# A change to a kernel

A Trainium2 kernel in raw Bass. Each change is traced through the code before it is run; then its result is given, and at the end why.

## The inputs

From the reference program:

~~~python
D_MODEL = 1024
BATCH = 1
SEQ = 1024
DEPTH = 1
DEC_BATCH = 8
DEC_SEQ = 1
PAST_LEN = 1024
PAGE_SIZE = 128
HEAD_DIM = 64
N_HEADS = 8
N_KV_HEADS = 2
GQA_GROUP = N_HEADS // N_KV_HEADS
WINDOW = 128
D_ATTN = N_HEADS * HEAD_DIM
D_KV = N_KV_HEADS * HEAD_DIM
D_LRU = 256
N_LRU_BLOCKS = 4
LRU_BLOCK = D_LRU // N_LRU_BLOCKS
LRU_CONV = 4
LRU_C = 8.0
D_SC = 256
SC_CONV = 3
D_MIX = D_ATTN + D_LRU + D_SC
D_IN = D_ATTN + 2 * D_KV + 2 * D_LRU + 3 * D_SC
D_FF = 2816
FFN_CONV = 3
EPS = 1e-6
kernel_name = "hymba_style_swa_rglru_shortconv_decoder_step"
_drawn_inputs = setup_inputs
def setup_inputs(seed: int = 0) -> dict:
    key = jax.random.key(seed)
    ks = jax.random.split(key, 32)
    nrm = jax.random.normal
    f32 = jnp.float32
    win = min(WINDOW, PAST_LEN)
    u = jax.random.uniform(ks[20], (DEPTH, D_LRU), f32, 0.9, 0.999)
    s = u ** (1.0 / LRU_C)
    lam = jnp.log(s) - jnp.log1p(-s)
    return {
        "x_prompt": nrm(ks[0], (BATCH, SEQ, D_MODEL), f32),
        "x_sample": nrm(ks[1], (DEC_BATCH, DEC_SEQ, D_MODEL), f32),
        "cache_k": nrm(ks[2], (DEPTH, DEC_BATCH, win, N_KV_HEADS, HEAD_DIM), f32),
        "cache_v": nrm(ks[3], (DEPTH, DEC_BATCH, win, N_KV_HEADS, HEAD_DIM), f32),
        "state_rglru": 0.5 * nrm(ks[4], (DEPTH, DEC_BATCH, D_LRU), f32),
        "state_lru_conv": 0.5 * nrm(ks[5], (DEPTH, DEC_BATCH, LRU_CONV - 1, D_LRU), f32),
        "state_sconv": 0.5 * nrm(ks[6], (DEPTH, DEC_BATCH, SC_CONV - 1, D_SC), f32),
        "state_ffn_conv": 0.5 * nrm(ks[7], (DEPTH, DEC_BATCH, FFN_CONV - 1, 2 * D_FF), f32),
        "g_mix": 1.0 + 0.02 * nrm(ks[8], (DEPTH, D_MODEL), f32),
        "w_in": nrm(ks[9], (DEPTH, D_MODEL, D_IN), f32) * D_MODEL ** -0.5,
        "sinks": 0.5 * nrm(ks[10], (DEPTH, N_HEADS), f32),
        "lru_conv_w": nrm(ks[11], (DEPTH, LRU_CONV, D_LRU), f32) * LRU_CONV ** -0.5,
        "lru_conv_b": 0.01 * nrm(ks[12], (DEPTH, D_LRU), f32),
        "lru_wa": nrm(ks[13], (DEPTH, N_LRU_BLOCKS, LRU_BLOCK, LRU_BLOCK), f32) * LRU_BLOCK ** -0.5,
        "lru_ba": 0.01 * nrm(ks[14], (DEPTH, D_LRU), f32),
        "lru_wi": nrm(ks[15], (DEPTH, N_LRU_BLOCKS, LRU_BLOCK, LRU_BLOCK), f32) * LRU_BLOCK ** -0.5,
        "lru_bi": 0.01 * nrm(ks[16], (DEPTH, D_LRU), f32),
        "lru_lambda": lam,
        "sc_conv_w": nrm(ks[17], (DEPTH, SC_CONV, D_SC), f32) * SC_CONV ** -0.5,
        "g_out": 1.0 + 0.02 * nrm(ks[18], (DEPTH, D_MIX), f32),
        "w_out": nrm(ks[19], (DEPTH, D_MIX, D_MODEL), f32) * D_MIX ** -0.5,
        "g_ffn": 1.0 + 0.02 * nrm(ks[21], (DEPTH, D_MODEL), f32),
        "w_up": nrm(ks[22], (DEPTH, D_MODEL, 2 * D_FF), f32) * D_MODEL ** -0.5,
        "ffn_conv_w": nrm(ks[23], (DEPTH, FFN_CONV, 2 * D_FF), f32) * FFN_CONV ** -0.5,
        "w_down": nrm(ks[24], (DEPTH, D_FF, D_MODEL), f32) * D_FF ** -0.5,
        "g_final": 1.0 + 0.02 * nrm(ks[25], (D_MODEL,), f32),
    }
def setup_inputs(seed=0):
    import zlib
    import numpy as np
    out = dict(_drawn_inputs(seed))
    spreads = {}
    factors = {'sinks': 8.0,
     'lru_ba': 8.0,
     'lru_bi': 8.0,
     'g_out': 29.919,
     'g_final': 21.907,
     'g_ffn': 7.19}
    for name, (base, spread) in spreads.items():
        noise = np.random.default_rng([zlib.crc32(name.encode()), seed]).standard_normal(out[name].shape)
        drawn = base * np.exp(spread * noise) if base else spread * noise
        out[name] = __import__('jax').numpy.asarray(drawn.astype(out[name].dtype))
    for name, factor in factors.items():
        out[name] = (out[name] * factor).astype(out[name].dtype)
    return out
~~~

## The kernel

This version passes the check below. Parts that the changes do not touch are left out, as marked.

~~~python
from contextlib import ExitStack
import numpy as np
import concourse.bass as bass
from concourse import mybir
F32 = mybir.dt.float32
F32R = mybir.dt.float32r
ALU = mybir.AluOpType
ACT = mybir.ActivationFunctionType
P = 128
D = 1024
KD = D // P
SEQ = 1024
NS = 8
T = SEQ + NS
NT = 3
TW = T // NT
LAST = TW - NS
HD = 64
G = 2
HG = 4
WIN = 128
NB = SEQ // WIN
FF = 2816
NF = FF // P
# ... lines 25 to 27 left out
MASKED = -1e30
C_LRU = 8.0
# ... lines 30 to 36 stand in the diff
LAST_SLOT0 = DOWN_SLOT0 + 2 * DOWNS
N_SLOTS = LAST_SLOT0 + 2
# ... lines 39 to 46 stand in the diff
Z_BLOCK = (0, 6, 7, 8, 9, 1, 2, 3, 4, 5, 10, 11, 13, 14, 12, 15)
FIRST_JOBS = tuple((s, t) for t in range(NT) for s in range(2))
FILL_JOB0 = NT * SC_SLOTS[0]
SB_JOB0 = NT * SB_SLOT0
X_SPLITS = NT * KD
OUT_JOB0 = NT * Z_SLOTS
UNITS = NB * G
FILLS = NT * 6 * KD // UNITS
FIRST_FILLS = 4
# ... lines 56 to 59 left out
FIN_GROUPS = [(t, g) for t in range(NT) for g in ((range(4), range(4, 8)) if t < NT - 1 else (range(4), range(4, 6), range(6, 7), range(7, 8)))]
FIN_POOL = KD - 2
FIN_ADDED = [(t, m) for t, g in FIN_GROUPS for m in g[1:]]
assert T % NT == 0 and TW % 2 == 0 and TW >= 256 and DOWN_SLOT0 % 4 == FFN_SLOT0 % 4 == 0
def pe_tasks():
    after, order = {}, []
    def put(place, name, reader):
        after.setdefault(place, []).append(name)
        order.append((name, reader))
# ... lines 69 to 83 left out
    put(OUT_JOB0, ("pv", UNITS - 2), "V")
    put(OUT_JOB0, ("norm", "A", 1), "A")
# ... lines 86 to 92 stand in the diff
SIDE = [name for name, _ in ORDER if name[0] == "sample" or name in (("norm", "A", 0), ("norm", "C", 0), ("norm", "A", 1))]
MAIN = [name for name, _ in ORDER if name not in SIDE]
SQ_STEPS = (("x", 0), ("x", 1), ("x", 2), ("B", 0), ("A", 0), ("C", 0), ("A", 1), ("C", 1), ("A", 2), ("C", 2))
def last_job(s):
    if s < 2:
        return FIRST_JOBS.index((s, NT - 1))
    if s < SB_SLOT0:
# ... lines 100 to 121 stand in the diff
    "p1": ("a11", "b11", "A", True), "p2": ("a12", "b21", "A", False),
    "p6": ("S2", "D2", "B", True), "p7": ("S3", "D3", "B", False), "p4": ("a22", "D4", "B", False),
    "p5": ("S1", "D1", "C", True), "p3": ("S4", "b22", "C", False),
# ... lines 125 to 152 stand in the diff
    return s + 1 if s < FFN_SLOT0 else s - 2 * NF + 1
def block_of(s):
# ... lines 155 to 161 stand in the diff
        return base + c if g == 0 else base + 4 + 6 * (g - 1) + (0, 1, 4, 5)[c]
    q = s - DOWN_SLOT0
# ... lines 164 to 185 left out
def build(nc, dram, outs):
    ctx = ExitStack()
    with ctx:
        def sb(name, shape, dt=F32):
            return ctx.enter_context(nc.sbuf_tensor(name, shape, dt))
        def sem(name):
            return ctx.enter_context(nc.semaphore(name))
        x_sb = sb("x_sb", [P, KD, T])
# ... lines 194 to 221 left out
        x2_sum = [att[:, o * TW:(o + 1) * TW] for o in (6, 0, 1)]
        x2_sq = [att[:, (7 + b) * TW:(8 + b) * TW] for b in range(2)]
# ... lines 224 to 278 left out
        PADC = SEQ + 2 + 3 * NS
        YC = PADC - 2
# ... lines 281 to 292 left out
        pad_g, tmp_g, tmp_u, y_g, y_u = scratch(PADC), scratch(YC), scratch(YC), scratch(T), scratch(T)
        pad_u = sb("pad_u", [P, PADC])[:, :]
        raw_view = [r[:, :] for r in raw] + [att[:, 3 * TW:3 * TW + KD * P]]
# ... lines 296 to 298 left out
        part_sum = [s_flat[:, i * HALF * P:(i + 1) * HALF * P] for i in range(len(SUMS))]
        stage = [s_flat[:, o:o + 2 * TW].rearrange("p (c t) -> p c t", c=2) for o in (0, 2 * TW)]
        act_d = nc.dram_tensor("act_d", [STORED, P, T], F32)
        x2_d = nc.dram_tensor("x2_d", [P, KD, T], F32)
        part_hi = {p: split_hi[e // 2][:, (e % 2) * HALF * P:(e % 2 + 1) * HALF * P] for e, p in enumerate(PART_HOME)}
        part_lo = {p: split_lo[e // 2][:, (e % 2) * HALF * P:(e % 2 + 1) * HALF * P] for e, p in enumerate(PART_HOME)}
        low, high = slice(0, HALF), slice(HALF, KD)
# ... lines 306 to 312 stand in the diff
            f"D{d + 2}": hx_lo[:, d * HALF:(d + 1) * HALF, :] for d in range(3)}
        x_f = {p: x_sb[:, k, t] for p, (k, t) in x_made.items()}
        psum = ctx.enter_context(nc.psum_tensor("psum", [P, 8 * 512], F32))
        job_ps = [psum[:, 512 * b:512 * b + TW] for b in range(3)]
        fin_ps = [psum[:, 512 * b:512 * b + TW] for b in FIN_BANK]
        bank = {c: psum[:, 512 * b:512 * b + TW] for c, b in BANK.items()}
# ... lines 319 to 325 left out
        raw_landed = [sem(f"raw_landed{r}") for r in range(RAW + 1)]
# ... lines 327 to 336 left out
        x2_sq_ready, x2_added = sem("x2_sq_ready"), sem("x2_added")
        x2_stored = [sem(f"x2_stored{t}") for t in range(NT)]
        x2_back = [sem(f"x2_back{t}") for t in range(NT)]
        x_part_made, x_hi_ready, x_ready = sem("x_part_made"), sem("x_hi_ready"), sem("x_ready")
        part_sum_ready, part_hi_ready, part_lo_ready = sem("part_sum_ready"), sem("part_hi_ready"), sem("part_lo_ready")
        product_done, read_by_act, read_by_dve = sem("product_done"), sem("read_by_act"), sem("read_by_dve")
        carried, state_out, tap_done, conv_done = sem("carried"), sem("state_out"), sem("tap_done"), sem("conv_done")
        w_hi_ready, w_lo_ready = sem("w_hi_ready"), sem("w_lo_ready")
        w0_landed, w0_hi_half, w0_lo_half = sem("w0_landed"), sem("w0_hi_half"), sem("w0_lo_half")
        h_hi_ready, h_ready = sem("h_hi_ready"), sem("h_ready")
        job_done, job_read = sem("job_done"), sem("job_read")
# ... lines 348 to 368 left out
        def tile(t):
            return slice(t * TW, (t + 1) * TW)
# ... lines 371 to 374 left out
        def f32(ap):
            return ap.bitcast(F32)
        block = ctx.enter_context(nc.Block())
        @block.sync
        def _(sp):
            w_dram = dram["w"]
            def load_slot(s):
                u, q = s - FFN_SLOT0, s - DOWN_SLOT0
                if RAW <= s < FFN_SLOT0 + RAW or q >= 4:
                    before = s - (RAW if s < DOWN_SLOT0 else 4)
                    sp.wait_ge(w_hi_ready, split_at(before))
                    sp.wait_ge(w_lo_ready, split_at(before))
# ... lines 387 to 393 stand in the diff
                sp.dma_start(act_d[n], act_f[0]).then_inc(act_stored, 16)
            def load_act(i):
# ... lines 396 to 402 stand in the diff
            for p in range(4):
                k = slice(2 * p, 2 * p + 2)
                if p < 2:
                    n = slice(p * KD * P // 2, (p + 1) * KD * P // 2)
                    sp.dma_start(raw[0][:, n], w_dram[Z_BLOCK[0]][:, n]).then_inc((w0_landed, raw_landed[0])[p], 16)
                sp.dma_start(x_sb[:, k, tile(0)], dram["x"][:, k, tile(0)]).then_inc(x0_landed[p], 16)
# ... lines 409 to 484 left out
        def _(pool):
# ... lines 486 to 498 left out
            def lo(s):
                pool.wait_ge(w_hi_ready, split_at(s))
                nc.gpsimd.tensor_tensor(split_lo[split_of(s)][:, :], raw_view[raw_of(s)],
                                        f32(split_hi[split_of(s)][:, :]), ALU.subtract).then_inc(w_lo_ready, 1)
            pool.wait_ge(h_ready, X_SPLITS)
            pool.wait_ge(w_lo_ready, 2)
# ... lines 505 to 508 left out
                                         base=0, pattern=[[1, WIN]], channel_multiplier=-1))
# ... lines 510 to 550 stand in the diff
                        pool.wait_ge(conv_done, 2 * (n - 1) + (2, 1)[c])
                        pool.wait_ge(state_out, 2 * (n - 1) + c + 1)
                    st = ffn_st[:, 16 * (2 * n + c):16 * (2 * n + c + 1)].rearrange("p (b k) -> p b k", b=NS)
                    nc.gpsimd.tensor_copy(samples(pad)[:, :, 0:2], st).then_inc(carried, 1)
                for c, pad in ((0, pad_g), (1, pad_u)):
                    pool.wait_ge(carried, 2 * n + c + 1)
                    pool.wait_ge(read_by_act, act_read(n, ("g", "u")[c]))
# ... lines 558 to 562 left out
            for t in range(NT - 1):
                ms = KD if t < NT - 2 else FIN_POOL
# ... lines 565 to 571 left out
        def _(act):
            link = Link(act, a_link)
            def hi(s):
                act.wait_ge(raw_landed[raw_of(s)], landed_at(s))
                q = s - DOWN_SLOT0
                before = split_before(s)
                if s < FFN_SLOT0 and before is not None:
                    act.wait_ge(job_done, last_job(before) + 1)
                elif 0 <= q < 4:
                    act.wait_ge(product_done, max(part_used(NF - 1, p) for p in PART_HOME[2 * q:2 * q + 2]))
                elif q >= 4:
                    act.wait_ge(half_done, before - DOWN_SLOT0 + 1)
                nc.scalar.activation(split_hi[split_of(s)][:, :], raw_view[raw_of(s)], ACT.Copy).then_inc(w_hi_ready, 1)
# ... lines 585 to 612 left out
            root(("norm", "x", 0), rstd[:, tile(0)], D)
# ... lines 614 to 616 left out
            root(("norm", "x", 1), rstd[:, tile(1)], D)
            root(("norm", "x", 2), rstd[:, tile(2)], D)
# ... lines 619 to 657 left out
                root(("norm", "B", t), rstd_b[:, tile(t)], 2 * P)
# ... lines 659 to 686 left out
            def square_c(t):
                act.wait_ge(job_read, SB_JOB0 + 2 * t + 2)
                if t:
                    act.wait_ge(task_done, done_at(("pv", UNITS - 1)))
                    act.wait_ge(task_done, done_at(("norm", "C", t - 1)))
                square(zb[:, 8:10, tile(t)], sq_c if t else sq_c0)
            def merged_c(t):
                act.wait_ge(cm_ready, t + 1)
                for k in range(2):
# ... lines 696 to 724 stand in the diff
                else:
                    block, half_ = divmod(("a11", "a12", "a21", "a22").index(name), 2)
                    s = FFN_SLOT0 + 2 * n + block
                    act.wait_ge(raw_landed[raw_of(s)], landed_at(s))
                    src = raw_view[raw_of(s)][:, half_ * HALF * P:(half_ + 1) * HALF * P]
                nc.scalar.activation(part_hi[name], src, ACT.Copy).then_inc(part_hi_ready, 1)
# ... lines 731 to 756 left out
            hi(OUT_SLOT0 + 2)
            root(("norm", "A", 1), rstd_a[1], HG * P)
# ... lines 759 to 766 stand in the diff
                if o == 4:
# ... lines 768 to 780 left out
                if o == 12:
                    root(("norm", "X", 0), rstd[:, tile(0)], D)
                if o == 17:
# ... lines 784 to 810 stand in the diff
                    act.wait_ge(conv_done, 2 * (n - 1) + (2, 1)[c])
                    act.wait_ge(state_out, 2 * (n - 1) + c + 1)
                pad, src = (pad_g, pad_u)[c], bank["EF"[c]]
                nc.scalar.activation(pad[:, 2 + 2 * TW:2 + SEQ], src[:, 0:LAST], ACT.Copy)
# ... lines 815 to 821 stand in the diff
                k = 3 * (2 * n + c)
                nc.scalar.activation((tmp_g, tmp_u)[c], (pad_g, pad_u)[c][:, 0:YC], ACT.Copy,
                                     scale=ffn_cw[:, k:k + 1]).then_inc(tap_done, 1)
            def silu(n):
                act.wait_ge(conv_done, 2 * n + 2)
                nc.scalar.activation(y_g, y_g, ACT.Silu).then_inc(silu_done, 1)
            def split_act(i):
                e = ENTRIES[i % len(ENTRIES)]
                act.wait_ge(act_landed[i % 2], 16 * (i // 2 + 1))
                if i < len(ENTRIES):
                    act.wait_ge(product_done, product_at(NF - 1, "p1" if i < 2 else "p2"))
                else:
                    act.wait_ge(half_done, 2 * (i - len(ENTRIES)) + 2)
# ... lines 835 to 858 stand in the diff
                    part(n + 1, "a11")
# ... lines 860 to 924 left out
        def _(dve):
# ... lines 926 to 936 left out
            def w_lo_ffn(s):
                dve.wait_ge(w_hi_ready, split_at(s))
                V.tensor_tensor(split_lo[split_of(s)][:, :], raw_view[raw_of(s)], f32(split_hi[split_of(s)][:, :]),
                                ALU.subtract).then_inc(w_lo_ready, 1)
# ... lines 941 to 971 left out
            reciprocal(("norm", "x", 0), rstd[:, tile(0)])
# ... lines 973 to 978 left out
            reciprocal(("norm", "x", 1), rstd[:, tile(1)])
            evac(2, k_sb)
            evac(3, x_pad[:, 3:])
            reciprocal(("norm", "x", 2), rstd[:, tile(2)])
# ... lines 983 to 1131 left out
                    reciprocal(("norm", "B", j - 28), rstd_b[:, tile(j - 28)])
# ... lines 1133 to 1210 left out
            def c_lo(t):
                dve.wait_ge(cm_ready, t + 1)
                dve.wait_ge(h_hi_ready, X_SPLITS + 2 * t + 2)
                for k in range(2):
                    ins = V.tensor_tensor(h_lo[:, 6 + k, tile(t)], c_out[k][:, tile(t)],
# ... lines 1216 to 1227 stand in the diff
                for k in ks:
                    ins = V.scalar_tensor_tensor(out=x_sb[:, k, tile(t)], in0=x_sb[:, k, tile(t)], scalar=gain_ffn[:, k:k + 1],
                                                 in1=rstd[:, tile(t)], op0=ALU.mult, op1=ALU.mult)
                ins.then_inc(x_part_made, 1)
            def x_diff(name, a, b, op):
                dve.wait_ge(x_part_made, X_MADE.index(name))
                V.tensor_tensor(x_f[name], x_f[a], x_f[b], op).then_inc(x_part_made, 1)
            def x_part_lo(name):
# ... lines 1236 to 1242 stand in the diff
                                ALU.add).then_inc(job_read, 1)
            for i in range(UNITS):
# ... lines 1245 to 1248 left out
                    reciprocal(("norm", "B", NT - 1), rstd_b[:, tile(NT - 1)])
# ... lines 1250 to 1284 left out
            sq_tree("A", 1, HG, sq_a01)
            w_lo_ffn(OUT_SLOT0 + 1)
# ... lines 1287 to 1303 stand in the diff
                if o < 2:
                    att_evac(UNITS - 2 + o)
# ... lines 1306 to 1334 left out
                    reciprocal(("norm", "X", 0), rstd[:, tile(0)])
                if o == 13:
# ... lines 1337 to 1361 stand in the diff
            def part_add(n, name):
                a, b = {"S1": ("a21", "a22"), "S2": ("a11", "S1"), "S3": ("a11", "a21"), "S4": ("a12", "S2")}[name]
                if name == "S1":
                    for s in (FFN_SLOT0 + 2 * n, FFN_SLOT0 + 2 * n + 1):
                        dve.wait_ge(raw_landed[raw_of(s)], landed_at(s))
                if b in SUMS:
                    dve.wait_ge(part_sum_ready, sum_at(n, b))
                right = part_sum[SUMS.index(b)] if b in SUMS else raw_part(n, b)
                V.tensor_tensor(part_sum[SUMS.index(name)], raw_part(n, a), right, ALU.add).then_inc(part_sum_ready, 1)
            def part_rest(n, name):
                dve.wait_ge(part_hi_ready, part_at(n, name))
                whole = part_sum[SUMS.index(name)] if name in SUMS else raw_part(n, name)
                V.tensor_tensor(part_lo[name], whole, f32(part_hi[name]), ALU.subtract).then_inc(part_lo_ready, 1)
            def read_v2(n):
                dve.wait_ge(product_done, product_at(n, "p6"))
                dve.wait_ge(read_by_act, act_read(n, "V1"))
                V.tensor_tensor(v2, v1, bank["B"], ALU.subtract).then_inc(read_by_dve, 1)
            def read_v3(n):
                dve.wait_ge(product_done, product_at(n, "p7"))
                V.tensor_tensor(v3, bank["B"], v1, ALU.subtract).then_inc(read_by_dve, 1)
            def read_c22(n):
                dve.wait_ge(product_done, product_at(n, "p5"))
                dve.wait_ge(read_by_dve, dve_read(n, "V3"))
                V.tensor_tensor(pad_u[:, 2 + TW:2 + 2 * TW], v3, bank["C"], ALU.subtract).then_inc(read_by_dve, 1)
            def read_c21(n):
                dve.wait_ge(product_done, product_at(n, "p4"))
                V.tensor_tensor(pad_u[:, 2:2 + TW], bank["B"], v1, ALU.subtract).then_inc(read_by_dve, 1)
            def read_c12(n):
                dve.wait_ge(product_done, product_at(n, "p3"))
                dve.wait_ge(read_by_dve, dve_read(n, "V2"))
                V.tensor_tensor(pad_g[:, 2 + TW:2 + 2 * TW], bank["C"], v2, ALU.add).then_inc(read_by_dve, 1)
            def tap_1(n, c):
                dve.wait_ge(tap_done, 2 * n + (2, 1)[c])
                pad, tmp, k = (pad_g, pad_u)[c], (tmp_g, tmp_u)[c], 3 * (2 * n + c) + 1
                link(V.scalar_tensor_tensor(out=tmp, in0=pad[:, 1:1 + YC], scalar=ffn_cw[:, k:k + 1], in1=tmp,
                                            op0=ALU.mult, op1=ALU.add))
            def tap_2(n, c):
                pad, tmp, y, k = (pad_g, pad_u)[c], (tmp_g, tmp_u)[c], (y_g, y_u)[c], 3 * (2 * n + c) + 2
# ... lines 1400 to 1410 left out
            def act_rest(i):
                e = ENTRIES[i % len(ENTRIES)]
                dve.wait_ge(act_hi_ready, i + 1)
                V.tensor_tensor(h_lo[:, e:e + 2, tile(0)], stage[i % 2], f32(h_hi[:, e:e + 2, tile(0)]), ALU.subtract).then_inc(act_split, 1)
            def last_rest(c):
                dve.wait_ge(last_hi_ready, c + 1)
                V.tensor_tensor(h_lo[:, 4 + c, :], act_f[c], f32(h_hi[:, 4 + c, :]), ALU.subtract).then_inc(last_split, 1)
            def down_evac(n):
                t, m = divmod(n % (NT * KD), KD)
                dve.wait_ge(down_done, n + 1)
                if n < NT * KD:
# ... lines 1422 to 1452 stand in the diff
                    part_add(n + 1, "S1")
                    part_rest(n + 1, "a11")
# ... lines 1455 to 1530 left out
        def _(pe):
# ... lines 1532 to 1594 left out
            def task(name):
                same = SIDE if name in SIDE else MAIN
                n = same.index(name)
                if n:
                    before = same[n - 1]
                    if name == ("pv", 0):
                        pe.wait_ge(read_v, read_at(("sample", 0)))
                    pe.wait_ge(read_a if ORDER[TASK[before]][1] == "A" else read_v, read_at(before))
                out_ps = side_ps if name in SIDE else task_ps
                kind = name[0]
                if kind == "norm":
                    _, which, t = name
                    if which == "X":
                        pe.wait_ge(x2_added, (KD - 1) * (t + 1))
                        total = x2_sum[t]
                    else:
                        pe.wait_ge(sq_sum_ready, SQ_STEPS.index((which, 0 if which == "B" else t)) + 1)
                        total = {"x": sq_x[t][:, 0, :], "B": sq_b[:, 0, tile(t)], "A": (sq_a if t > 1 else sq_a01)[:, 0, :],
                                 "C": (sq_c if t else sq_c0)[:, 0, :]}[which]
                    ins = mm(out_ps[:, 0:TW], ones[:, :], total, start=True, stop=True)
                if kind == "v":
                    for b in range(4):
                        n = 4 * name[1] + b
                        ins = nc.tensor.transpose(task_ps[:, b * P:(b + 1) * P], vT[:, n * WIN:(n + 1) * WIN], ident[:, :])
                if kind == "pv":
                    u = name[1]
                    n = u // 2
                    pe.wait_ge(probs_t_ready, u + 1)
                    blocks = [1] if n == 0 else [0, 1]
                    for b in blocks:
                        for g in range(G):
                            ins = mm(task_ps[g * HD:(g + 1) * HD, 0:2 * WIN], v_tok[:, n - 1 + b, g * HD:(g + 1) * HD],
                                     probs_t[:, b, 2 * g * WIN:2 * (g + 1) * WIN], start=(b == blocks[0]), stop=(b == 1))
                if kind == "sample":
                    sample(name[1]).then_inc(task_done, 1)
                    return
                ins.then_inc(task_done, 1)
# ... lines 1632 to 1686 left out
            for i in range(UNITS):
# ... lines 1688 to 1692 left out
                lo = FIRST_FILLS if i == 0 or early else 0
# ... lines 1694 to 1702 left out
                for name in AFTER.get(("late", i), []):
# ... lines 1704 to 1710 stand in the diff
                if j == 2:
                    pe.wait_ge(read_a, read_at(("norm", "A", 1)))
                if m == 0:
                    pe.wait_ge(h_ready, X_SPLITS + 2 * t + 1)
# ... lines 1715 to 1717 left out
                for k in range(KD):
                    if m == 0 and k == 6:
                        pe.wait_ge(h_ready, X_SPLITS + 2 * t + 2)
                    wh, wl = wslot(s, k)
                    xh, xl = xs(k)
# ... lines 1723 to 1725 left out
                ins.then_inc(job_done, 1)
                for name in AFTER.get(J, []):
# ... lines 1728 to 1746 stand in the diff
                    for p, (a, b) in enumerate(((wh, xh), (wh, xl), (wl, xh))):
                        ins = mm(bank[to], a, b, start=(fresh and k == p == 0),
                                 stop=(k == HALF - 1 and p == 2), skip_group_check=True)
                ins.then_inc(product_done, 1)
            def down_pair(i):
# ... lines 1752 to 1754 left out
                for m in range(KD):
# ... lines 1756 to 1765 left out
                    for kk in range(2):
                        wh, wl = wslot(s, kk * 4 + m % 4)
                        xh, xl = h_hi[:, e + kk, tile(0)], h_lo[:, e + kk, tile(0)]
# ... lines 1769 to 1773 left out
                        ins.then_inc(down_done, 1)
# ... lines 1775 to 1786 stand in the diff
                t, m = divmod(n, KD)
                g = fin_group(t, m)
                ms = FIN_GROUPS[g][1]
                if m != ms[-1]:
                    return
                if len(ms) > 1:
                    pe.wait_ge(fin_added, FIN_ADDED.index((t, m)) + 1)
# ... lines 1794 to 1828 left out
    cols = np.arange(2048)
# ... lines 1830 to 1883 left out
~~~

## The check

Each version is built for the chip and then run in the instruction-level simulator with its race detector on. The run must end, and the outputs must be finite and agree with the reference within bounds. A version can fail by a data race, a semaphore race, a deadlock, NaN or inf, wrong values, a read of memory that it has not written, or a refusal by the build. The simulator fills memory that was never written with NaN and refuses most reads of bytes that still belong to an earlier tile.

## Change 1, to the kernel above

~~~diff
--- before.py
+++ after.py
@@ -30,7 +30,8 @@
 RAW, SPLIT = 3, 2
 Z_SLOTS = 16
 OUT_SLOT0 = Z_SLOTS
-FFN_SLOT0 = OUT_SLOT0 + NT * KD
+OUT_SLOTS = 2 * KD
+FFN_SLOT0 = OUT_SLOT0 + OUT_SLOTS
 DOWN_PAIRS = NG - 1
 DOWNS = NT * DOWN_PAIRS
 DOWN_SLOT0 = FFN_SLOT0 + 2 * NF
@@ -39,8 +40,8 @@
 DOWN_BANK = (1, 2, 7, 3, 6, 4, 0, 5)
 FIN_BANK = (3, 6, 4, 5)
 FIN_FREE = (4, 5, 6, 8)
-POOL_SLOT0 = OUT_SLOT0 + 12
 HALF = KD // 2
+SPLIT_OUT = {1: 4, 2: 5, 3: 6, 4: 7, 9: 8, 10: 9, 11: 10, 12: 11, 17: 12, 18: 13, 19: 14, 20: 15}
 ENTRIES = (0, 2, 6)
 STORED = 2 * DOWN_PAIRS
 K_SLOT, LX_SLOTS, LG_SLOTS, V_SLOT, Q_SLOT0, SC_SLOTS, SU_SLOTS, SB_SLOT0 = 0, (1, 3), (2, 4), 5, 6, (10, 12), (11, 13), 14
@@ -86,7 +87,7 @@
     put(OUT_JOB0 + 1, ("pv", UNITS - 1), "V")
     for o, name in ((3, "C1"), (5, "A2"), (8, "C2"), (11, "X0"), (16, "X1")):
         put(OUT_JOB0 + o, ("norm", name[0], int(name[1])), "A")
-    put(("first", "p1"), ("norm", "X", 2), "A")
+    put(("first", "c12"), ("norm", "X", 2), "A")
     return after, order
 AFTER, ORDER = pe_tasks()
 TASK = {name: n for n, (name, _) in enumerate(ORDER)}
@@ -100,22 +101,28 @@
         return NT * (s + 1) - 1
     if s < Z_SLOTS:
         return OUT_JOB0 - 2 + s - SB_SLOT0
-    return OUT_JOB0 + s - OUT_SLOT0
+    return OUT_JOB0 + max(o for o in range(NT * KD) if out_slot(o) == s)
+def out_block(o):
+    t, i = divmod(o, KD)
+    return KD - 1 - i if t == 1 else i
+def out_slot(o):
+    t, i = divmod(o, KD)
+    return OUT_SLOT0 + (i, KD - 1 - i if i < HALF else KD + i - HALF, 3 * HALF - 1 - i if i < HALF else KD + i)[t]
 def split_of(s):
     if s in (SPLIT, SPLIT + 1):
         return s
     if s in (SB_SLOT0, SB_SLOT0 + 1):
         return 2 + s - SB_SLOT0
-    if OUT_SLOT0 <= s < FFN_SLOT0 - 4:
-        return (1, 0, 2, 3)[(s - OUT_SLOT0) % 4]
-    if FFN_SLOT0 - 4 <= s < FFN_SLOT0:
-        return (s - OUT_SLOT0) % 4
+    if OUT_SLOT0 <= s < FFN_SLOT0:
+        return (1, 0, 2, 3, 1, 0, 2, 3, 3, 2, 0, 1, 1, 0, 2, 3)[s - OUT_SLOT0]
     if s >= FFN_SLOT0:
         return s % 4
     return s % SPLIT
 def split_before(s):
     return max((r for r in range(s) if split_of(r) == split_of(s)), default=None)
 PARTS = ("a11", "S2", "a12", "S3", "S1", "a21", "a22", "S4")
+FIRST_PARTS = ("a12", "a11", "a21", "a22")
+SECOND_PARTS = ("S2", "S3", "S1", "S4", "a11", "a12", "a21", "a22")
 PART_HOME = ("a11", "S2", "a12", "S3", "S1", "a21", "a22", "S4")
 SUMS = ("S1", "S2", "S3", "S4")
 PRODUCTS = {
@@ -125,28 +132,41 @@
     "g1": ("a11", "t2a", "E", True), "g2": ("a12", "t2b", "E", False),
     "u1": ("a21", "t2a", "F", True), "u2": ("a22", "t2b", "F", False),
 }
-BANK = {"A": 3, "B": 4, "C": 5, "E": 6, "F": 0}
-FIRST_ORDER = ("p1", "p6", "p5", "p2", "p7", "p4", "g1", "g2", "u1", "u2", "p3")
+FIRST_PRODUCTS = {
+    "c12": (("a11", "b12"), ("a12", "b22"), "C"), "c22": (("a21", "b12"), ("a22", "b22"), "D"),
+    "c11": (("a11", "b11"), ("a12", "b21"), "A"), "c21": (("a21", "b11"), ("a22", "b21"), "B"),
+    "g2": (("a11", "t2a"), ("a12", "t2b"), "E"), "u2": (("a21", "t2a"), ("a22", "t2b"), "F"),
+}
+BANK = {"A": 3, "B": 4, "C": 5, "D": 1, "E": 6, "F": 0}
+FIRST_ORDER = ("c12", "c22", "c11", "c21", "g2", "u2")
 UP_ORDER = ("p1", "g1", "p6", "p2", "g2", "p7", "p5", "u1", "p4", "u2", "p3")
-FIRST_PARTS = ("a11", "S2", "S1", "a12", "S3", "a22", "a21", "S4")
-X_PARTS = ("b11", "b21", "b22", "D1", "D2", "D3", "D4", "t2a", "t2b")
-X_MADE = ("b11", "b21", "b12", "D1", "b22", "D3", "D2", "D4", "t2a", "t2b")
+X_PARTS = ("b11", "b21", "b12", "b22", "D2", "D3", "t2a", "t2b", "D4", "D1")
+X_MADE = ("b11", "b21", "b12", "b22", "D1", "D3", "D2", "D4", "t2a", "t2b")
+FIRST_READS = ("c22", "c21", "c12", "c11", "g", "u")
 ACT_READS = ("V1", "c11", "g", "u")
 DVE_READS = ("V2", "V3", "c22", "c21", "c12")
 def product_at(n, name):
-    return len(UP_ORDER) * n + (UP_ORDER if n else FIRST_ORDER).index(name) + 1
+    if n == 0:
+        return FIRST_ORDER.index(name) + 1
+    return len(FIRST_ORDER) + len(UP_ORDER) * (n - 1) + UP_ORDER.index(name) + 1
+def parts_by(n):
+    return len(FIRST_PARTS) + len(PARTS) * n
 def part_at(n, name):
-    return len(PARTS) * n + (PARTS if n else FIRST_PARTS).index(name) + 1
+    if n == 0:
+        return FIRST_PARTS.index(name) + 1
+    return parts_by(n - 1) + (SECOND_PARTS if n == 1 else PARTS).index(name) + 1
 def part_used(n, name):
+    if n == 0:
+        return max((product_at(0, p) for p, (*pairs, _) in FIRST_PRODUCTS.items() if name in dict(pairs)), default=0)
     return max(product_at(n, p) for p, (part, _, _, _) in PRODUCTS.items() if part == name)
 def act_read(n, name):
-    return len(ACT_READS) * n + ACT_READS.index(name) + 1
+    return FIRST_READS.index(name) + 1 if n == 0 else len(FIRST_READS) + len(ACT_READS) * (n - 1) + ACT_READS.index(name) + 1
 def dve_read(n, name):
-    return len(DVE_READS) * n + DVE_READS.index(name) + 1
+    return len(DVE_READS) * (n - 1) + DVE_READS.index(name) + 1
 def sum_at(n, name):
-    return len(SUMS) * n + SUMS.index(name) + 1
+    return len(SUMS) * (n - 1) + SUMS.index(name) + 1
 def raw_of(s):
-    return s % RAW if s < FFN_SLOT0 else (1, 2, 0, 3)[(s - FFN_SLOT0) % 4]
+    return s % RAW if s < FFN_SLOT0 else (FFN_SLOT0 % RAW, (FFN_SLOT0 + 1) % RAW, (FFN_SLOT0 + 2) % RAW, RAW)[(s - FFN_SLOT0) % 4]
 def landed_at(s):
     return 16 * sum(raw_of(r) == raw_of(s) for r in range(s + 1))
 def split_at(s):
@@ -155,7 +175,7 @@
     if s < OUT_SLOT0:
         return Z_BLOCK[s]
     if s < FFN_SLOT0:
-        return Z_SLOTS + (s - OUT_SLOT0) % KD
+        return Z_SLOTS + next(out_block(o) for o in range(NT * KD) if out_slot(o) == s)
     base = Z_SLOTS + KD
     if s < DOWN_SLOT0:
         g, c = divmod(s - FFN_SLOT0, 4)
@@ -306,7 +326,7 @@
         t0, t1, t2 = (slice(t * TW, (t + 1) * TW) for t in range(NT))
         x_made = {"b11": (low, t0), "b21": (high, t0), "b12": (low, t1), "b22": (high, t1), "t2a": (low, t2), "t2b": (high, t2),
                   "D1": (low, t0), "D2": (high, t1), "D3": (low, t1), "D4": (high, t0)}
-        x_home = {"b11": (low, t0), "b21": (high, t0), "b22": (high, t1), "D1": (low, t1), "t2a": (low, t2), "t2b": (high, t2)}
+        x_home = {"b11": (low, t0), "b21": (high, t0), "b22": (high, t1), "b12": (low, t1), "D1": (low, t1), "t2a": (low, t2), "t2b": (high, t2)}
         x_hi = {p: h_hi[:, k, t] for p, (k, t) in x_home.items()} | {
             f"D{d + 2}": hx_hi[:, d * HALF:(d + 1) * HALF, :] for d in range(3)}
         x_lo = {p: h_lo[:, k, t] for p, (k, t) in x_home.items()} | {
@@ -387,7 +407,7 @@
                 elif u == RAW:
                     sp.wait_ge(task_done, done_at(("norm", "C", 2)))
                 elif u >= 4:
-                    sp.wait_ge(part_lo_ready, len(PARTS) * (u // 2 - 1))
+                    sp.wait_ge(part_lo_ready, parts_by(u // 2 - 2))
                 sp.dma_start(raw_view[raw_of(s)], w_dram[block_of(s)]).then_inc(raw_landed[raw_of(s)], 16)
             def store_act(n):
                 sp.wait_ge(act_ready, n + 1)
@@ -396,7 +416,7 @@
                 t, g = divmod(i, DOWN_PAIRS)
                 sp.wait_ge(act_stored, 16 * (2 * g + 2))
                 if i < 2:
-                    sp.wait_ge(part_lo_ready, len(PARTS) * NF)
+                    sp.wait_ge(part_lo_ready, parts_by(NF - 1))
                 else:
                     sp.wait_ge(act_split, i - 1)
                 sp.dma_start(stage[i % 2], act_d[2 * g:2 * g + 2, :, t * TW:(t + 1) * TW].rearrange("c p t -> p c t")).then_inc(act_landed[i % 2], 16)
@@ -510,41 +530,10 @@
             nc.gpsimd.affine_select(out=mask[:, WIN:], in_=mask[:, WIN:], compare_op=ALU.is_ge, fill=MASKED,
                                     base=0, pattern=[[-1, WIN]], channel_multiplier=1).then_inc(consts_made, 1)
             nc.gpsimd.memset(gate_w, 0.0).then_inc(gate_zeroed, 1)
-            for m in range(1, KD):
-                pool.wait_ge(x2_sq_ready, m + 1)
-                if m > 1:
-                    pool.wait_ge(x2_added, m - 1)
-                nc.gpsimd.tensor_tensor(x2_sum[0], x2_sum[0], x2_sq[m % 2], ALU.add).then_inc(x2_added, 1)
-            pool.wait_ge(w_lo_ready, POOL_SLOT0)
-            for s in range(POOL_SLOT0, FFN_SLOT0):
-                lo(s)
-            def raw_part(name):
-                block, half_ = divmod(("a11", "a12", "a21", "a22").index(name), 2)
-                return raw_view[raw_of(FFN_SLOT0 + block)][:, half_ * HALF * P:(half_ + 1) * HALF * P]
-            def first_sum(name, a, b):
-                nc.gpsimd.tensor_tensor(part_sum[SUMS.index(name)], a, b, ALU.add).then_inc(part_sum_ready, 1)
-                pool.wait_ge(part_sum_ready, sum_at(0, name))
-            def first_lo(name):
-                pool.wait_ge(part_hi_ready, part_at(0, name))
-                whole = part_sum[SUMS.index(name)] if name in SUMS else raw_part(name)
-                nc.gpsimd.tensor_tensor(part_lo[name], whole, f32(part_hi[name]), ALU.subtract).then_inc(part_lo_ready, 1)
-            for s in (FFN_SLOT0, FFN_SLOT0 + 1):
-                pool.wait_ge(raw_landed[raw_of(s)], landed_at(s))
-            pool.wait_ge(h_ready, X_SPLITS + 2 * NT)
-            first_sum("S1", raw_part("a21"), raw_part("a22"))
-            first_sum("S2", raw_part("a11"), part_sum[0])
-            first_lo("a11")
-            first_lo("S2")
-            first_sum("S3", raw_part("a11"), raw_part("a21"))
-            first_lo("S1")
-            first_lo("a12")
-            first_sum("S4", raw_part("a12"), part_sum[1])
-            first_lo("S3")
-            first_lo("a22")
-            first_lo("a21")
-            first_lo("S4")
             pool.wait_ge(state_landed, 16)
             pool.wait_ge(x_ready, len(X_PARTS))
+            nc.gpsimd.memset(pad_g[:, 0:2], 0.0)
+            nc.gpsimd.memset(pad_u[:, 0:2], 0.0)
             for n in range(NF):
                 for c, pad in ((0, pad_g), (1, pad_u)):
                     if n:
@@ -696,29 +685,33 @@
                     ins = nc.scalar.activation(h_hi[:, 6 + k, tile(t)], c_out[k][:, tile(t)], ACT.Copy)
                 ins.then_inc(h_hi_ready, 1)
             def x2_square(j):
-                t, m = divmod(j, KD)
+                t, i = divmod(j, KD)
+                m = out_block(j)
                 act.wait_ge(job_read, OUT_JOB0 + j + 1)
-                if m > 2:
-                    act.wait_ge(x2_added, (KD - 1) * t + m - 2)
-                elif m and t:
+                if i > 2:
+                    act.wait_ge(x2_added, (KD - 1) * t + i - 2)
+                elif i and t:
                     act.wait_ge(x2_added, (KD - 1) * t)
-                nc.scalar.activation(x2_sq[m % 2] if m else x2_sum[t], x_sb[:, m, tile(t)], ACT.Square).then_inc(x2_sq_ready, 1)
-                if m % 2:
-                    act.dma_start(x2_d[:, m - 1:m + 1, tile(t)], x_sb[:, m - 1:m + 1, tile(t)]).then_inc(x2_stored[t], 16)
+                nc.scalar.activation(x2_sq[i % 2] if i else x2_sum[t], x_sb[:, m, tile(t)], ACT.Square).then_inc(x2_sq_ready, 1)
+                if i % 2:
+                    ms = slice(m // 2 * 2, m // 2 * 2 + 2)
+                    act.dma_start(x2_d[:, ms, tile(t)], x_sb[:, ms, tile(t)]).then_inc(x2_stored[t], 16)
             def x_part_hi(name):
                 act.wait_ge(x_part_made, X_MADE.index(name) + 1)
                 if name in ("b11", "b21"):
                     act.wait_ge(job_done, OUT_JOB0 + KD)
-                elif name in ("b22", "D1"):
+                elif name in ("b12", "b22"):
                     act.wait_ge(job_done, OUT_JOB0 + 2 * KD)
+                elif name == "D1":
+                    act.wait_ge(product_done, product_at(0, "c22"))
                 elif name in ("t2a", "t2b"):
                     act.wait_ge(job_done, OUT_JOB0 + 3 * KD)
                 nc.scalar.activation(x_hi[name], x_f[name], ACT.Copy).then_inc(x_hi_ready, 1)
             def part(n, name):
-                if n:
+                if n == 0 or n == 1 and name in SUMS:
+                    act.wait_ge(job_done, last_job(split_before(FFN_SLOT0 + PART_HOME.index(name) // 2)) + 1)
+                else:
                     act.wait_ge(product_done, part_used(n - 1, name))
-                else:
-                    act.wait_ge(job_done, OUT_JOB0 + NT * KD - 4 + PART_HOME.index(name) // 2 + 1)
                 if name in SUMS:
                     act.wait_ge(part_sum_ready, sum_at(n, name))
                     src = part_sum[SUMS.index(name)]
@@ -759,8 +752,8 @@
             probs_t_copy(UNITS - 1)
             hi(OUT_SLOT0 + 3)
             for o in range(NT * KD):
-                if o and o <= NT * KD - 4:
-                    hi(OUT_SLOT0 + o + 3)
+                if o in SPLIT_OUT:
+                    hi(OUT_SLOT0 + SPLIT_OUT[o])
                 if o == 2:
                     square_c(1)
                     merged_ab(1)
@@ -784,27 +777,29 @@
                     root(("norm", "X", 1), rstd[:, tile(1)], D)
                 for j in SQ_AT.get(o, ()):
                     x2_square(j)
-                for name in {14: ("b11",), 15: ("b21",), 19: ("b22", "D1"), 20: ("D2",), 21: ("D3",), 22: ("D4",)}.get(o, ()):
+                for name in {14: ("b11",), 15: ("b21",), 18: ("b12", "b22"), 21: ("D2",), 22: ("D3",)}.get(o, ()):
                     x_part_hi(name)
-                for name in {21: ("a11",), 22: ("S2",), 23: ("S1", "a12", "S3")}.get(o, ()):
+                for name in {21: ("a12",), 22: ("a11",), 23: ("a21",)}.get(o, ()):
                     part(0, name)
             x2_square(NT * KD - 1)
-            for name in FIRST_PARTS[5:]:
-                part(0, name)
+            part(0, "a22")
             def samples(pad):
                 return pad[:, SEQ + 2:SEQ + 2 + 3 * NS].rearrange("p (b k) -> p b k", b=NS)
             def read_v1(n):
                 act.wait_ge(product_done, product_at(n, "p1"))
-                if n:
+                if n > 1:
                     act.wait_ge(read_by_dve, dve_read(n - 1, "c21"))
                 nc.scalar.activation(v1, bank["A"], ACT.Copy).then_inc(read_by_act, 1)
             def read_c11(n):
                 act.wait_ge(product_done, product_at(n, "p2"))
-                if n:
-                    act.wait_ge(conv_done, 2 * n)
-                else:
+                act.wait_ge(conv_done, 2 * n)
+                nc.scalar.activation(pad_g[:, 2:2 + TW], bank["A"], ACT.Copy).then_inc(read_by_act, 1)
+            def read_first(name):
+                act.wait_ge(product_done, product_at(0, name))
+                if name in ("c11", "c12"):
                     act.wait_ge(x_ready, len(X_PARTS))
-                nc.scalar.activation(pad_g[:, 2:2 + TW], bank["A"], ACT.Copy).then_inc(read_by_act, 1)
+                pad, t = (pad_g, pad_u)[name[1] == "2"], int(name[2]) - 1
+                nc.scalar.activation(pad[:, 2 + t * TW:2 + (t + 1) * TW], bank[FIRST_PRODUCTS[name][2]], ACT.Copy).then_inc(read_by_act, 1)
             def read_rest(n, c):
                 act.wait_ge(product_done, product_at(n, ("g2", "u2")[c]))
                 if n:
@@ -815,7 +810,8 @@
                 nc.scalar.activation(samples(pad)[:, :, 2], src[:, LAST:], ACT.Copy).then_inc(read_by_act, 1)
             def tap(n, c):
                 act.wait_ge(carried, 2 * n + c + 1)
-                act.wait_ge(read_by_dve, dve_read(n, ("c12", "c21")[c]))
+                if n:
+                    act.wait_ge(read_by_dve, dve_read(n, ("c12", "c21")[c]))
                 act.wait_ge(read_by_act, act_read(n, ("g", "u")[c]))
                 if n:
                     act.wait_ge(conv_done, 2 * (n - 1) + (2, 1)[c])
@@ -835,24 +831,28 @@
                 nc.scalar.activation(h_hi[:, e:e + 2, tile(0)], stage[i % 2], ACT.Copy).then_inc(act_hi_ready, 1)
             def split_last(c):
                 act.wait_ge(act_ready, STORED + c + 1)
-                act.wait_ge(product_done, len(UP_ORDER) * NF)
+                act.wait_ge(product_done, product_at(NF - 1, UP_ORDER[-1]))
                 nc.scalar.activation(h_hi[:, 4 + c, :], act_f[c], ACT.Copy).then_inc(last_hi_ready, 1)
-            read_v1(0)
             root(("norm", "X", 2), rstd[:, tile(2)], D)
+            read_first("c22")
             x_part_hi("t2a")
             x_part_hi("t2b")
-            read_c11(0)
-            part(1, "a11")
-            part(1, "S2")
+            x_part_hi("D4")
+            x_part_hi("D1")
+            read_first("c21")
+            for name in SECOND_PARTS[0:4]:
+                part(1, name)
+            read_first("c12")
+            read_first("c11")
+            for name in SECOND_PARTS[4:6]:
+                part(1, name)
             read_rest(0, 0)
-            for name in ("a12", "S3", "S1", "a21"):
-                part(1, name)
             read_rest(0, 1)
-            part(1, "a22")
             tap(0, 1)
             for n in range(1, NF):
                 more = n < NF - 1
-                part(n, "S4")
+                for name in SECOND_PARTS[6:] if n == 1 else PARTS[7:]:
+                    part(n, name)
                 tap(n - 1, 0)
                 read_v1(n)
                 if more:
@@ -1216,12 +1216,13 @@
                                           f32(h_hi[:, 6 + k, tile(t)]), ALU.subtract)
                 ins.then_inc(h_ready, 1)
             def x2_add(j):
-                t, m = divmod(j, KD)
-                if m == 0:
+                t, i = divmod(j, KD)
+                if i == 0:
                     return
                 dve.wait_ge(x2_sq_ready, j + 1)
-                dve.wait_ge(x2_added, (KD - 1) * t + m - 1)
-                V.tensor_tensor(x2_sum[t], x2_sum[t], x2_sq[m % 2], ALU.add).then_inc(x2_added, 1)
+                if j > 1:
+                    dve.wait_ge(x2_added, (KD - 1) * t + i - 1)
+                V.tensor_tensor(x2_sum[t], x2_sum[t], x2_sq[i % 2], ALU.add).then_inc(x2_added, 1)
             def x_norm(t, name):
                 ks = range(HALF) if name in ("b11", "b12", "t2a") else range(HALF, KD)
                 dve.wait_ge(x2_stored[t], 16 * HALF)
@@ -1236,7 +1237,7 @@
                 dve.wait_ge(x_hi_ready, X_PARTS.index(name) + 1)
                 V.tensor_tensor(x_lo[name], x_f[name], f32(x_hi[name]), ALU.subtract).then_inc(x_ready, 1)
             def out_evac(j):
-                t, m = divmod(j, KD)
+                t, m = j // KD, out_block(j)
                 dve.wait_ge(job_done, OUT_JOB0 + j + 1)
                 dve.wait_ge(x_back[m], 16)
                 V.tensor_tensor(x_sb[:, m, tile(t)], job_ps[(OUT_JOB0 + j) % 3], x_sb[:, m, tile(t)],
@@ -1287,17 +1288,14 @@
             for o in range(NT * KD):
                 if o == 0:
                     w_lo_ffn(OUT_SLOT0 + 2)
-                elif OUT_SLOT0 + o + 3 < POOL_SLOT0:
-                    w_lo_ffn(OUT_SLOT0 + o + 3)
+                elif o in SPLIT_OUT:
+                    w_lo_ffn(OUT_SLOT0 + SPLIT_OUT[o])
                 for j in SQ_AT.get(o, ()):
-                    if j >= KD:
-                        x2_add(j)
+                    x2_add(j)
                 if o == 17:
                     x_norm(1, "b12")
                 if o == 18:
-                    x_norm(1, "b22")
-                if o == 19:
-                    x_part_lo("b22")
+                    x_part_lo("b12")
                 if o == 2:
                     sq_tree("C", 1, 2, sq_c)
                 out_evac(o)
@@ -1337,25 +1335,22 @@
                     x_norm(0, "b11")
                 if o == 14:
                     x_norm(0, "b21")
+                if o == 15:
                     x_part_lo("b11")
-                if o == 15:
                     x_part_lo("b21")
                 if o == 16:
                     reciprocal(("norm", "X", 1), rstd[:, tile(1)])
                 if o == 17:
+                    x_norm(1, "b22")
+                if o == 18:
+                    x_part_lo("b22")
+                if o == 19:
                     x_diff("D1", "b11", "b12", ALU.subtract)
-                if o == 18:
+                if o == 20:
                     x_diff("D3", "b12", "b22", ALU.subtract)
-                if o == 19:
                     x_diff("D2", "b22", "D1", ALU.add)
-                    x_part_lo("D1")
-                if o == 20:
+                if o == 21:
                     x_diff("D4", "b21", "D2", ALU.subtract)
-                    x_part_lo("D2")
-                if o == 21:
-                    x_part_lo("D3")
-                if o == 22:
-                    x_part_lo("D4")
             def raw_part(n, name):
                 block, half_ = divmod(("a11", "a12", "a21", "a22").index(name), 2)
                 return raw_view[raw_of(FFN_SLOT0 + 2 * n + block)][:, half_ * HALF * P:(half_ + 1) * HALF * P]
@@ -1422,31 +1417,34 @@
                     dve.wait_ge(x2_back[t], 16)
                 src = down_ps[m] if n < NT * KD else fin_ps[n % 4]
                 V.tensor_tensor(x_sb[:, m, tile(t)], src, x_sb[:, m, tile(t)], ALU.add).then_inc(down_read, 1)
+            for name in FIRST_PARTS[0:3]:
+                part_rest(0, name)
             x2_add(NT * KD - 1)
-            V.memset(pad_u[:, 0:2], 0.0)
-            read_v2(0)
+            part_rest(0, "a22")
+            x_part_lo("D2")
+            x_part_lo("D3")
             reciprocal(("norm", "X", 2), rstd[:, tile(2)])
             x_norm(2, "t2a")
-            read_v3(0)
+            x_norm(2, "t2b")
             x_part_lo("t2a")
-            x_norm(2, "t2b")
-            read_c22(0)
             x_part_lo("t2b")
-            V.memset(pad_g[:, 0:2], 0.0)
-            read_c21(0)
-            dve.wait_ge(part_lo_ready, len(PARTS))
-            for name in ("S1", "S2", "S3", "S4"):
+            x_part_lo("D4")
+            x_part_lo("D1")
+            for name in SUMS:
                 part_add(1, name)
-            for name in ("a11", "S2", "a12", "S3", "S1", "a21"):
+            for name in SECOND_PARTS[0:4]:
+                part_rest(1, name)
+            for name in SECOND_PARTS[4:6]:
                 part_rest(1, name)
             for n in range(1, NF):
                 more = n < NF - 1
-                read_c12(n - 1)
+                if n > 1:
+                    read_c12(n - 1)
                 tap_1(n - 1, 1)
-                part_rest(n, "a22")
+                part_rest(n, "a21" if n == 1 else "a22")
                 tap_2(n - 1, 1)
                 tap_1(n - 1, 0)
-                part_rest(n, "S4")
+                part_rest(n, "a22" if n == 1 else "S4")
                 tap_2(n - 1, 0)
                 read_v2(n)
                 if more:
@@ -1704,7 +1702,7 @@
                     task(name)
             for j in range(NT * KD):
                 t, m = divmod(j, KD)
-                s = OUT_SLOT0 + j
+                s = out_slot(j)
                 J = OUT_JOB0 + j
                 pe.wait_ge(w_lo_ready, s + 1)
                 pe.wait_ge(job_read, J - 1 if j < 2 else J - 2)
@@ -1728,19 +1726,33 @@
                     task(name)
                 if j == 0:
                     transposes(UNITS - 1)
+            def first_product(name):
+                *pairs, to = FIRST_PRODUCTS[name]
+                for c, (part, x) in enumerate(pairs):
+                    pe.wait_ge(part_lo_ready, part_at(0, part))
+                    pe.wait_ge(x_ready, X_PARTS.index(x) + 1)
+                    for k in range(HALF):
+                        cols = slice(k * P, (k + 1) * P)
+                        wh, wl, xh, xl = part_hi[part][:, cols], part_lo[part][:, cols], x_hi[x][:, k, :], x_lo[x][:, k, :]
+                        for p, (a, b) in enumerate(((wh, xh), (wh, xl), (wl, xh))):
+                            ins = mm(bank[to], a, b, start=(c == k == p == 0), stop=(c == 1 and k == HALF - 1 and p == 2))
+                ins.then_inc(product_done, 1)
             def product(n, name):
                 part, x, to, fresh = PRODUCTS[name]
                 pe.wait_ge(part_lo_ready, part_at(n, part))
-                if n == 0:
-                    pe.wait_ge(x_ready, X_PARTS.index(x) + 1)
+                pe.wait_ge(x_ready, len(X_PARTS))
                 if name == "p2":
                     pe.wait_ge(read_by_act, act_read(n, "V1"))
                 if name in ("p7", "p4", "p3"):
                     pe.wait_ge(read_by_dve, dve_read(n, {"p7": "V2", "p4": "V3", "p3": "c22"}[name]))
-                if n and name in ("p1", "g1", "u1"):
+                if name in ("p1", "g1", "u1"):
                     pe.wait_ge(read_by_act, act_read(n - 1, {"p1": "c11", "g1": "g", "u1": "u"}[name]))
-                if n and name in ("p6", "p5"):
-                    pe.wait_ge(read_by_dve, dve_read(n - 1, {"p6": "c21", "p5": "c12"}[name]))
+                if name in ("p6", "p5"):
+                    before = {"p6": "c21", "p5": "c12"}[name]
+                    if n == 1:
+                        pe.wait_ge(read_by_act, act_read(0, before))
+                    else:
+                        pe.wait_ge(read_by_dve, dve_read(n - 1, before))
                 for k in range(HALF):
                     cols = slice(k * P, (k + 1) * P)
                     wh, wl, xh, xl = part_hi[part][:, cols], part_lo[part][:, cols], x_hi[x][:, k, :], x_lo[x][:, k, :]
@@ -1775,12 +1787,13 @@
                     elif m % 4 == 3:
                         ins.then_inc(half_done, 1)
             pe.wait_ge(job_read, OUT_JOB0 + NT * KD)
-            for n in range(NF):
-                for name in UP_ORDER if n else FIRST_ORDER:
+            for name in FIRST_ORDER:
+                first_product(name)
+                for name_ in AFTER.get(("first", name), []):
+                    task(name_)
+            for n in range(1, NF):
+                for name in UP_ORDER:
                     product(n, name)
-                    if n == 0:
-                        for name_ in AFTER.get(("first", name), []):
-                            task(name_)
             for i in range(DOWNS):
                 down_pair(i)
             def fin_sum(n):
~~~

### Trace

1. The hunks in order.
 - Constants: the out-projection gets 16 slots instead of 24; `POOL_SLOT0` goes; `SPLIT_OUT` maps job o to the slot split there.
 - `put(("first","c12"), ("norm","X",2))` moves a task.
 - `out_block`, `out_slot`, `split_of` and `last_job` are redefined.
 - Unit n=0 becomes six plain products in `FIRST_PRODUCTS`, with new bank D = 1 and new part counts, read counts and orders.
 - `raw_of` is generalised. `x_home` gains b12.
 - The Pool work (tile 0 sums, `lo`, first parts) is removed, and pad memsets move to Pool.
 - Activation, Vector and PE queues are rewritten to match.

2. Slot map. For t=0, slots are 0..7. For t=1, i=0..3 gives 7,6,5,4 and i=4..7 gives 8,9,10,11. For t=2, i=0..3 gives 11,10,9,8 and i=4..7 gives 12..15.
 Blocks: t=1 uses 7-i, so slots 7..4 hold blocks 7..4, matching t=0, and slots 8..11 hold 3,2,1,0. For t=2, slots 11,10,9,8 are needed for blocks 0,1,2,3, which agrees. Slots 12..15 hold 4..7. `block_of` takes the first o and is consistent.

3. Split buffers. `split_of` for slots 0..15 is 1,0,2,3,1,0,2,3,3,2,0,1,1,0,2,3.
 Predecessors: 4 after 0, 5 after 1, 6 after 2, 7 after 3, 8 after 7 (3), 9 after 6 (2), 10 after 5 (0), 11 after 4 (1), 12 after 11, 13 after 10, 14 after 9, 15 after 8.
 Last jobs: slots 0..3 at o=0..3; 7,6,5,4 at o=8,9,10,11; 11,10,9,8 at o=16,17,18,19; 12..15 at o=20..23. `hi` waits for `last_job(before)+1`. `SPLIT_OUT` at o=1 splits slot 4, needing job 0; at o=9 slot 8, needing job 8; at o=17 slot 12, needing job 16. PE runs job 8 with slot 7, split at o=4. No cycle there.

4. Does PE's `pe.wait_ge(w_lo_ready, s + 1)` match increment order? Slots 0..3 first, then 4..15 ascending by Vector. For j=8, s=7 needs 8 splits in all plus 16, and `s` includes `OUT_SLOT0`. Job 12 uses slot 8, split at o=9. Vector's `w_lo_ffn` at o=9 precedes `out_evac(9)`, and hi(8) waits job 8. Job 12 needs evac of 10. At o=12, slot 11 hi waits job 11 done. Job 15 uses slot 11: satisfied. Slot 15 at o=20 waits job 19; job 23 follows. Closed.

5. Raw loading. `raw_of` for FFN slots: `FFN_SLOT0`=32, 32%3=2, then 0, 1, then 3. Before it was 40%3=1,2,0. Slots `RAW <= s < FFN_SLOT0 + RAW` wait on slot s-3, whose raw is the same modulo 3: slot 32 pairs with 29 (2), 33 with 30 (0), 34 with 31 (1). Slot 35 is u==RAW. Slot 36 (u=4) has raw 2, waits `parts_by(0)`=4 for slot 32. Unit 0 occupies slots 32,33 (raws 2,0), unit 1 slots 34,35 (raws 1,3), unit 2 slots 36,37 (raws 2,0), so its load needs unit 0's a11..a22 lo done: 4. For u=6, `parts_by(1)`=12. The assertion `DOWN_SLOT0 % 4 == FFN_SLOT0 % 4 == 0` holds: 32, and 32+44=76.

6. Does the unit 0 lo read imply every raw reader finished? Part lo increments come from Vector alone, `part_rest` in order a12,a11,a21,a22, each after hi. `part_add` now starts at n=1. `sum_at(1,S1)`=1 agrees.

7. Part homes at n=0. `PART_HOME` a11,S2 in split 0; a12,S3 in 1; S1,a21 in 2; a22,S4 in 3. `part(0,a12)` waits `last_job(split_before(33))+1`: split 1's previous slot is 12 (o=20). At o=21: fine. a11 waits slot 13 (o=21), at o=22. a21 waits slot 14 (o=22), at o=23. a22 waits slot 15 (o=23). The `split_before` range includes r=s-1, and for 32+i (i=0..3) the greatest r with that split is 28 (split 1), 29 (0), 30, 31; slot 33 sees 32 only as split 0. Correct.
 Part lo writes share those homes; hi having waited job_done orders them through `part_hi_ready`. Sums at n=1 use the unused halves, S2 and so on, waiting the same jobs; their lo goes through hi.

8. n=1 plain parts wait `part_used(0, name)`: a11 and a12 used by c12, c11, g2: max is g2=5; a21, a22: u2=6. The expression `for p, (*pairs, _) in ...items()` unpacks three; `dict(pairs)` maps part to x. Fine. Vector `part_rest(1,"a11")` waits the hi.

9. PE first products. c12 needs a12 by `pairs` b12 with a11: `part_at(0,a11)`=2, x_ready for b12 = 3; then a12 with b22: x_ready 4. c22: a21, a22 (4). c11: b11, b21. c21 likewise. g2: t2a = 7, t2b = 8.
 x_ready order on Vector: b11, b21 (o=15), b12 (o=18 top), b22 (o=18 end), D2, D3, t2a, t2b, D4, D1. It matches `X_PARTS`. Activation hi: b11 (14), b21 (15), b12,b22 (18), D2 (21), D3 (22), t2a,t2b,D4,D1. It matches.
 X_MADE order: b11 (13), b21 (14), b12 (17), b22 (17 end), D1 (19), D3, D2 (20), D4 (21), t2a, t2b. Matches.

10. In-place hazards on `x_f`. D1 overwrites b11's place (low,t0) in `x_sb`; b11 lo must have read it on Vector at o=15, earlier, and hi before. D3 writes (low,t1) over b12 at o=20; b12 lo at o=18. D2 over b22 (high,t1), b22 lo at o=18. D4 over b21 at o=21; b21 lo at o=15. Each lo waited the hi, so Activation reads are done. Does a Vector write after a Vector read, or read after write, have waits? `x_diff` waits `x_part_made` of the prior one. Activation hi for b12 at o=18 waits `X_MADE.index("b12")+1`=3, made at o=17. D1 hi goes to h_hi (low,t1), where b12 is. It waits `product_at(0,"c22")`=2, but b12's use ends in c12 (1) and c22 (2). c22 uses a21·b12. Fine. D1's `x_lo` also follows D1 hi.

11. Could h_hi (low,t1) be written by b12 hi while out jobs read it? It waits job_done for 16 jobs. At o=18 on Activation; jobs through 15 finish earlier. `x_part_hi("b12")` at o=18 on Activation needs `x_part_made` 3, made by Vector at o=17 before `out_evac(17)`; norm X 1 task sits at job 16's place and its reciprocal on Vector is at o=16 end. x_norm(1,b22) at o=17 end. Vector at o=18: `x_part_lo("b12")` before `out_evac(18)` waits Activation hi b12, which sits after `hi(13)` at o=18 needing job 17 done, and `SQ_AT[18]` squares, whose contents are left out. Job 17 needs evac of 15. Fine if squares refer to jobs below 18.

12. Norm X 1 task after job 16 waits `x2_added` 14, and X0 after job 11 waits 7. Vector now adds j=1..7 as well, in `SQ_AT.get(o)` before `out_evac(o)`. The SQ_AT table is left out, but it drives Activation too. Adds for i=1 with t=0: j=1 skips the wait on x2_added, yet x2_sq_ready 2 covers Activation's two writes. For j=9, waits 7: trivial.
 `x2_square` for t=1 stores pairs: i odd, m=7-i even, pair m..m+1, both squared by then; evac order covers both. `x_norm` waits 64.

13. x2_square's i=1, t>0 waits 7t; i=2 waits too, buffer 0 last used at i=6. Good. i=3 waits 7t+1.

14. Bank D = 1, bank F = 0, both job banks. Job J=48+j with j=23: 71%3=2; 22 → 1, 21 → 0. PE waits `job_read, OUT_JOB0+NT*KD` before first products, so all evacuated. Bank D is later unused until down banks.
 Down bank 1 reuse comes after the c22 read. Task banks for norm X 2 lie in the left-out `task_ps`/`side_ps`; X is not in SIDE, so task_ps. Products A,B,C,E,F = 3,4,5,6,0 as before, D=1 a job bank: distinct from task_ps unless it aliases a job bank, and job_ps are 0..2 while tasks ran between jobs.

15. Norm X 2 after c12: waits x2_added 21. Vector's `x2_add(23)` comes after three `part_rest(0,..)`; part a21 hi at Activation o=23, then square 23, then a22 hi. No cycle. Vector then part_rest a22, D2 lo, D3 lo, then reciprocal X 2; Activation root X 2 comes after part a22. PE c22 needs a22. Good. Activation `read_first("c22")` waits c22; then t2a hi needs x_norm(2), Vector not blocked by Activation beyond the root. Then D1, c21, parts with sums: Vector's sums follow `x_part_lo("D1")`. c21 uses no late x.

16. Unit 0's reads. Activation order c22, c21, c12, c11, g, u equals `FIRST_READS`. c12 and c11 write pad_g after x_ready 10; c22 and c21 write pad_u freely, since `pad_u` is its own tensor: `sb("pad_u")`. pad_g is scratch over x_sb or h regions, so guarded. `tmp` guarded later in `tap`, after all.
 Vector's sums at n=1 wait raw landing; `part_sum` lies on `s_flat`; the old code ordered S sums on Pool after `h_ready` X_SPLITS+6. Vector now starts them after its out loop, where PE had run all out jobs. Users of s_flat finished.

17. Pool memsets pad_g[:,0:2] after x_ready 10; who orders them before Activation's tap? Pool tensor_copy `carried` follows: is Pool's memset complete when `carried` rises? The memset has no increment. The Trainium skill's GPSIMD page says consecutive Pool instructions are no barrier between cores; yet completion of a later instruction requires all eight cores to finish it, and each core processes its queue in order, so the memset precedes `carried`'s completion. Same queue, in-order per core. Activation `tap(0,1)` waits `carried` 2, after both memsets.

18. Read by PE at n=1: p1 waits act_read(0,"c11")=4; p6 waits c21=2 (bank B); p5 waits c12=3 (bank C); g1 g=5; u1 u=6. p1 part a11 at n=1: part_at=4+5=9. UP_ORDER starts p1, g1 needs a11, p6 S2 (part 5), p2 a12 needs 10. Order of parts: S2,S3,S1,S4,a11,a12,a21,a22. Vector: six before loop, then a21, a22 inside n=1 around taps. Activation: six, read_rest x2, tap(0,1), then a21, a22, tap(0,0), read_v1(1). Vector tap_1(0,1) waits tap_done 1; a21 next; tap_2; tap_1(0,0) waits tap_done 2, which Activation issues after a22 hi. No circularity. p4 needs a22; fine.

19. `read_v1(1)`: no `read_by_dve` wait at n=1, since v1 has no earlier reader. v1 writes a scratch; x_ready held. `dve_read(1,V2)`=1. read_c12(0) is dropped. `read_c11(1)` waits conv_done 2. Vector c22(1) and c21(1) write pad_u, n=1, in the Vector queue after the convolution reads.

20. Vector's read_v2(1) sees `act_read(1,V1)`=7: 6+0+0+1. Bank conflicts: F and E as before. Stores: `part_lo_ready >= parts_by(21)` = 4+176 = 180; total 4+8+160+8=180. `split_last` waits product_at(21,"p3")=6+231=237, total 6+21*11=237. Consistent.

21. Forecast. Every count tried agrees. The riskiest new access is D1 over b12 in `h_hi`, closed by `product_at(0, "c22")`; the second is `x2_add` moving to Vector under an unprinted `SQ_AT`. The run is expected to end with correct values.

Verdict before the run: it passes the check (chance of passing: 71 in 100).

### Result

The version passed the check.

## Why change 1 passed

A near version failed with a data race:

~~~text
RaceCondition: Single-core race (core 0)
READ(x_sb) without proper synchronization with prior op WRITE(x_sb) which is DVE instruction #644, but this READ is only synchronized with DVE instructions through #639.
Prior Instruction I-4144 : DVE Memset wait:S[x_ready]>=10 out=[dt.float32@x_sb_set:[[8256, 128], [1, 2]]] mode=Const constant=0 
Current Instruction I-1572 : ACT Activation wait:S[read_by_act]>=5 out=[dt.float32@x_sb_set+1050:[[8256, 128], [1, 1048]]] in=[dt.float32@x_sb_set:[[8256, 128], [1, 1048]], 0, dt.float32@const_set+160:[[292, 128], [1, 1]], 0] func=ActivationFunctionType.Copy  update:S[tap_done]++1
~~~

From that version to this one:

~~~diff
--- before.py
+++ after.py
@@ -533,4 +533,6 @@
             pool.wait_ge(state_landed, 16)
             pool.wait_ge(x_ready, len(X_PARTS))
+            nc.gpsimd.memset(pad_g[:, 0:2], 0.0)
+            nc.gpsimd.memset(pad_u[:, 0:2], 0.0)
             for n in range(NF):
                 for c, pad in ((0, pad_g), (1, pad_u)):
@@ -1420,5 +1422,4 @@
             x2_add(NT * KD - 1)
             part_rest(0, "a22")
-            V.memset(pad_u[:, 0:2], 0.0)
             x_part_lo("D2")
             x_part_lo("D3")
@@ -1434,6 +1435,4 @@
             for name in SECOND_PARTS[0:4]:
                 part_rest(1, name)
-            dve.wait_ge(x_ready, len(X_PARTS))
-            V.memset(pad_g[:, 0:2], 0.0)
             for name in SECOND_PARTS[4:6]:
                 part_rest(1, name)
~~~

The weakest place is columns 0:2 of `pad_g`, the zeros that the first tap reads. In the earlier passing kernel the memset stood on Vector before `read_c21(0)`, and `tap` always waited for `read_by_dve`, whose `read_c12(0)` increment came after the memset. Change 1 moves unit 0's reads to Activation and puts that wait under `if n:`, so at n = 0 no wait of `tap` itself is on Vector.

The near version kept the memset on Vector. Its message shows the tap of `pad_g` (`read_by_act` >= 5, which is `act_read(0, "g")`) synchronized with DVE only through #639, while the memset is #644. #639 is likely `part_add(1, "S4")`, reached through `part_sum_ready`; four `part_rest` calls lie between.

Here Pool does both memsets and then `tensor_copy(...).then_inc(carried, 1)`, and the tap keeps `act.wait_ge(carried, 2 * n + c + 1)`. The Trainium skill's GPSIMD page has each core finish its share of one instruction before starting the next, and completion needs all eight. Memset and copy cover the same partitions, so `carried` implies the zeros.

The deciding rule, from the message and code: the tap needs a wait that covers the memset, such as one on an increment attached to the memset itself or to a later compute instruction of the same engine, as `carried` is here. The near version was not run on a chip.

The trace in hindsight. The forecast was right. Step 17 decided it: it asked who orders the memsets and closed on `carried`, though it did not mention the `read_by_dve` wait now under `if n:`.

False steps:
- Step 4, "Job 12 needs evac of 10": `job_read` >= `J - 2` covers jobs through 9.
- Step 11, "Job 17 needs evac of 15": jobs through 14.
- Step 20, "4+176 = 180; total 4+8+160+8=180": `parts_by(21)` is 4 + 8 * 21 = 172, and so is the total. Step 21's "Every count tried agrees" inherits this; the wait is still met.

Steps 4 (Vector's splits of slots 0 and 3), 11 and 12 (`SQ_AT`), 14 (`task_ps`) and 16 (users of `s_flat`) rested on left-out lines. The pass settles those doubts for the simulator.

To carry over. When a change moves an engine's reads elsewhere and drops a wait on that engine, list every other write the wait also ordered, such as a padding memset without an increment, and find the semaphore that now follows it.
